# A change to a kernel

A Trainium2 kernel in Tile. Each change is traced through the code before it is run; then its result is given, and at the end why.

## The inputs

From the reference program:

~~~python
D_MODEL = 1024
BATCH = 1
SEQ = 1024
DEPTH = 1
DEC_BATCH = 8
DEC_SEQ = 1
PAST_LEN = 8192
PAGE_SIZE = 128
S5_WIDTH = D_MODEL // 2
S5_GROUP = 16
S5_GROUPS = S5_WIDTH // S5_GROUP
S5_STATE = 64
DT_MIN = 1e-3
DT_MAX = 1e-1
RWKV_HEAD = 64
RWKV_WIDTH = D_MODEL // 2
RWKV_HEADS = RWKV_WIDTH // RWKV_HEAD
W_LORA = 64
A_LORA = 64
G_LORA = 128
N_SHIFT = 3 * RWKV_WIDTH + W_LORA + A_LORA + G_LORA
RWKV_SPLITS = (RWKV_WIDTH, 2 * RWKV_WIDTH, 3 * RWKV_WIDTH, 3 * RWKV_WIDTH + W_LORA, 3 * RWKV_WIDTH + W_LORA + A_LORA)
N_IN = S5_WIDTH + N_SHIFT + 2 * D_MODEL
D_FF = 128 * ((8 * D_MODEL // 3 + 127) // 128)
N_MOD = 9
NORM_EPS = 1e-6
GN_EPS = 64e-5
kernel_name = 'hybrid_s5_rwkv7_macaron_adaln_step'
_first_inputs = setup_inputs
_narrow_inputs = setup_inputs
~~~

The reference program's inputs, by name, type and shape:

~~~text
x_prompt: float32 [1, 1024, 1024]
x_sample: float32 [8, 1, 1024]
c_prompt: float32 [1, 1024]
c_sample: float32 [8, 1024]
state_s5_re: float32 [8, 32, 64]
state_s5_im: float32 [8, 32, 64]
state_wkv: float32 [8, 8, 64, 64]
state_shift: float32 [8, 1792]
w_ada: float32 [1024, 9216]
b_ada: float32 [9216]
g_ffn1: float32 [1024]
g_mix: float32 [1024]
g_ffn2: float32 [1024]
g_final: float32 [1024]
ffn1_w1: float32 [1024, 2816]
ffn1_w3: float32 [1024, 2816]
ffn1_w2: float32 [2816, 1024]
ffn2_w1: float32 [1024, 2816]
ffn2_w3: float32 [1024, 2816]
ffn2_w2: float32 [2816, 1024]
w_in: float32 [1024, 4352]
mu_shift: float32 [1792]
s5_lam_re: float32 [32, 64]
s5_lam_im: float32 [32, 64]
s5_log_dt: float32 [32]
s5_b_re: float32 [32, 64, 16]
s5_b_im: float32 [32, 64, 16]
s5_c_re: float32 [32, 16, 64]
s5_c_im: float32 [32, 16, 64]
s5_d: float32 [512]
s5_glu_v: float32 [512, 1024]
s5_glu_g: float32 [512, 1024]
rwkv_w0: float32 [512]
rwkv_w2: float32 [64, 512]
rwkv_a0: float32 [512]
rwkv_a2: float32 [64, 512]
rwkv_g2: float32 [128, 512]
rwkv_k_k: float32 [512]
rwkv_k_a: float32 [512]
rwkv_r_k: float32 [8, 64]
rwkv_ln_w: float32 [512]
rwkv_ln_b: float32 [512]
rwkv_proj: float32 [512, 1024]
w_out: float32 [1024, 1024]
~~~

## The kernel

This version passes the check below. Parts that the changes do not touch are left out, as marked.

~~~python
import math
from contextlib import ExitStack
from itertools import cycle
import numpy as np
import concourse.bacc as bacc
import concourse.bass as bass
import concourse.tile as tile
from concourse import mybir
from concourse.bass_utils import run_bass_kernel_spmd
F32 = mybir.dt.float32
F32R = mybir.dt.float32r
I32 = mybir.dt.int32
U32 = mybir.dt.uint32
AF = mybir.ActivationFunctionType
ALU = mybir.AluOpType
AX = mybir.AxisListType
PSUM = bass.MemoryType.PSUM
DRAM = bass.MemoryType.DRAM
P = 128
D = 1024
KD = D // P
NP = 1024
NB = 8
T = NP + NB
CH = T // 3
LP = NP - 2 * CH
FF = 2816
NF = FF // P
NORM_EPS = 1e-6
GN_EPS = 64e-5
HS = (slice(0, 64), slice(64, 128))
CF = (("ident", P), ("ones", P), ("bones", P), ("su", 64), ("ui", 64), ("up", P), ("i64", 64))
CF_W = sum(w for _, w in CF)
def host_consts():
# ... lines 35 to 49 left out
    return np.ascontiguousarray(cf)
def cs(c):
    return slice(c * CH, (c + 1) * CH)
class Net:
    def __init__(self, tc, ins, outs, ctx):
        self.tc = tc
        self.nc = tc.nc
        self.i = ins
        self.o = outs
        self.io = {**ins, **outs}
        self.ctx = ctx
        self.n = 0
        self.gates = {}
        self.a = {}
    def nm(self, s):
        self.n += 1
        return f"{s}_{self.n}"
    def pool(self, ctx, name, bufs=1, space=None, side=None):
        kw = dict(name=name, bufs=bufs)
        if space is not None:
            kw["space"] = space
        if space is not DRAM:
            kw["reuse_waits"] = "tile"
        if side is not None:
            kw["side"] = side
        return ctx.enter_context(self.tc.tile_pool(**kw))
    def t(self, pool, shape, tag, dt=F32, bufs=None):
        kw = {} if bufs is None else {"bufs": bufs}
        return pool.tile(list(shape), dt, name=self.nm(tag), tag=tag, **kw)
# ... lines 79 to 97 left out
    def split(self, hi, lo, src):
        nc = self.nc
        nc.scalar.copy(hi, src)
        nc.vector.tensor_sub(lo, src, hi.bitcast(F32))
    def wload(self, *srcs, pool=None):
        nc = self.nc
        wp, (nr, nw) = pool or self.wp
# ... lines 105 to 115 left out
    def wcols(self, w, j, n=P):
        return self.wload(w[:, j * n:(j + 1) * n].rearrange("(k p) f -> p k f", p=P))
    def dense(self, terms, c, cols=None):
        nc = self.nc
        cols = cs(c) if cols is None else cols
        n = cols.stop - cols.start
        pt = self.t(self.pp, [P, n], next(self.banks))
        last = len(terms) - 1
        for q, (wh, wl, xh, xl) in enumerate(terms):
            nc.tensor.matmul(pt, wh, xh[:, cols], start=q == 0, stop=False)
            nc.tensor.matmul(pt, wh, xl[:, cols], start=False, stop=False)
            nc.tensor.matmul(pt, wl, xh[:, cols], start=False, stop=q == last)
        return pt
    def tr(self, out, in_):
        k = in_.shape[0]
        self.nc.tensor.transpose(out, in_, self.ident[:k, :k])
# ... lines 132 to 144 left out
        pt = self.t(self.pp, [P, KD, 9], "mm")
# ... lines 146 to 149 left out
        pt = self.t(self.pp, [P, 104], "mm")
# ... lines 151 to 161 left out
        pt = self.t(self.pp, [P, 512], "ada")
# ... lines 163 to 181 left out
    def norm_params(self, q, ks):
        nc = self.nc
        a = self.a[q]
        n = ks.stop - ks.start
        sc = self.mod[:, 24 * q + 8 + ks.start:24 * q + 8 + ks.stop, :]
        nc.vector.scalar_tensor_tensor(
            a[:, ks, :], sc, 1.0, self.gn[:, 8 * q + ks.start:8 * q + ks.stop].unsqueeze(2).to_broadcast([P, n, 9]),
            op0=ALU.add, op1=ALU.mult)
    def gate_params(self, q, mul):
        nc = self.nc
        if q not in self.gates:
            g = self.gates[q] = self.t(self.cp, [P, 8, 9], f"modG{q}")
            nc.vector.tensor_scalar(g, self.mod[:, 24 * q + 16:24 * q + 24, :], mul, None, op0=ALU.mult)
        return self.gates[q]
    def rsqrt(self, pt, scale, eps_col, pool, floor=None, n=CH, m=P, tmp=None):
        nc = self.nc
        sfx = "" if n == CH else str(n)
# ... lines 199 to 220 left out
        pt = self.t(self.pp, [P, CH], tag)
# ... lines 222 to 247 left out
    def norm_steps(self, h, q, pool, params=True):
        self.a[q] = self.t(self.cp, [P, 8, 9], f"modA{q}")
        if params:
            self.norm_params(q, slice(0, 8))
        rs = {}
        def scale(c, tag):
            rs[c] = self.rstd_chunk(h, c, pool, tag)
        return scale, lambda c, xh, xl: self.norm_apply(h, q, c, rs.pop(c), xh, xl, pool)
    def resid(self, h, hin, pt, g, d, c):
        nc = self.nc
        np_ = LP if c == 2 else CH
        c0 = c * CH
        nc.vector.scalar_tensor_tensor(
            h[d][:, c0:c0 + np_], pt[:, :np_], g[:, d, 0:1], hin[d][:, c0:c0 + np_],
            op0=ALU.mult, op1=ALU.add)
        if c == 2:
            tm = self.t(self.cp, [P, NB], "resid_s", bufs=4)
            nc.vector.tensor_mul(tm, pt[:, LP:], g[:, d, 1:9])
            nc.vector.tensor_add(h[d][:, NP:], tm, hin[d][:, NP:])
    def ffn(self, h, q, w1, w3, w2, xh, xl, gp, groups, hooks=None, wp2=None, wide=None):
        nc = self.nc
        def hidden(a1, a3, gh, gl, c):
            p1 = self.dense([(a1[0][:, k], a1[1][:, k], xh[k], xl[k]) for k in range(KD)], c)
            p3 = self.dense([(a3[0][:, k], a3[1][:, k], xh[k], xl[k]) for k in range(KD)], c)
            s = self.t(gp, [P, CH], "silu", bufs=2)
            nc.scalar.activation(s, p1, AF.Silu)
            nc.vector.tensor_mul(s, s, p3)
            self.split(gh[:, cs(c)], gl[:, cs(c)], s)
            if hooks is not None:
                next(hooks, None)
        def out(b, gt, c):
            g = self.gate_params(q, 0.5)
            for d in range(KD):
                ds_ = slice(d * P, (d + 1) * P)
                p2 = self.dense([(b[e][0][:, ds_], b[e][1][:, ds_], *gt[e]) for e in range(len(gt))], c)
                self.resid(h, h, p2, g, d, c)
        tiles = lambda: [self.t(gp, [P, T], tg, F32R, bufs=3) for tg in ("gh", "gl")]
        load2 = lambda fs: [self.wload(w2[f * P:(f + 1) * P, :], pool=wp2) for f in fs]
        for fs in groups:
            aw, gt, b = {}, {}, None
            for step in wide or ("H.0", "H.1", "O0", "O1", "O2"):
                if callable(step):
                    step()
                elif step[0] == "O":
                    b = b or load2(fs)
                    out(b, [gt[e] for e in range(len(fs))], int(step[1]))
                else:
                    cc, e = step[1:].split(".")
                    for e in (range(len(fs)) if e == "*" else (int(e),)):
                        if e not in aw:
                            aw[e] = self.wcols(w1, fs[e]), self.wcols(w3, fs[e])
                            gt[e] = tiles()
                        for c in (range(3) if cc == "" else (int(cc),)):
                            hidden(*aw[e], *gt[e], c)
# ... lines 302 to 393 left out
    def cmul(self, ore, oim, are, aim, bre, bim, t1, eng=None):
        e = eng or self.nc.vector
        e.tensor_mul(ore, are, bre)
        e.tensor_mul(t1, aim, bim)
        e.tensor_sub(ore, ore, t1)
        e.tensor_mul(oim, are, bim)
        e.tensor_mul(t1, aim, bre)
        e.tensor_add(oim, oim, t1)
# ... lines 402 to 417 left out
        pt = self.t(self.pp, [P, 3, 16], "ada")
# ... lines 419 to 530 left out
    def s5_quarter(self, qd, X, Xs, us, Z, h0, zs, dbc, pool, tag):
# ... lines 532 to 553 left out
        S = self.t(pool, [P, 4, 2, 144], "q_S")
        for gp in range(4):
# ... lines 556 to 561 left out
        R = self.t(pool, [P, 4, 2, P], "q_R")
# ... lines 563 to 571 left out
        for gp in range(4):
# ... lines 573 to 575 left out
        H = self.t(pool, [P, 4, 2, P + 1], "q_H")
# ... lines 577 to 621 left out
    def s5_mix(self, X, usT, zout, pool, tag="mm"):
        nc, v, i = self.nc, self.nc.vector, self.i
        self.s5_fin = self.t(pool, [P, 2, 16], "s5_fin", bufs=1)
        self.s5_xs = self.t(pool, [P, 2, NB, 16], "s5_xs", bufs=1)
        dbc = self.t(pool, [P, 512], "s5_dbc", bufs=1)
        nc.scalar.dma_start(dbc, i["s5_d"].rearrange("(o c) -> o c", o=1).to_broadcast([P, 512]))
        h0 = self.t(pool, [P, 2, NB, 16], "s5_h0", bufs=1)
        for z, nm in enumerate(("state_s5_re", "state_s5_im")):
            hr = self.t(pool, [P, P], "s5_hr", bufs=1)
            nc.scalar.dma_start(hr, i[nm].rearrange("b (gp g2) n -> (b gp) (g2 n)", g2=2))
            pt = self.t(self.pp, [P, P], tag)
            self.tr(pt, hr)
            v.tensor_copy(h0[:, z].rearrange("p b g -> p (b g)"), pt)
        Xs = self.t(pool, [16, 8, 8, 16], "s5_Xs", bufs=1)
        nc.gpsimd.memset(Xs, 0.0)
        us2 = self.t(pool, [P, 4, 16], "s5_us2", bufs=1)
        v.memset(us2, 0.0)
        pt = self.t(self.pp, [NB, 512], tag)
        for ct in range(4):
            self.tr(pt[:, ct * P:(ct + 1) * P], usT[:, ct, :])
        us = self.t(pool, [16, 2, 512], "s5_us", bufs=1)
        v.tensor_copy(us[0:NB, 0, :], pt)
        v.tensor_copy(us2[:, :, 8:16], usT)
        pt = self.t(self.pp, [16, 512], tag)
        for ct in range(4):
            self.tr(pt[:, ct * P:(ct + 1) * P], us2[:, ct, :])
        v.tensor_copy(us[:, 1, :], pt)
        zs = self.t(pool, [NB, 512], "s5_zs", bufs=1)
        Z = self.t(pool, [P, 8, 512], "s5_Z", bufs=1)
        for qd in range(4):
            self.s5_quarter(qd, X, Xs, us, Z, h0, zs, dbc, pool, tag)
        for ct in range(4):
            z = self.t(pool, [P, T], "s5_z", bufs=1)
            for hf in range(2):
                pt = self.t(self.pp, [P, 4, P], tag)
                for q in range(4):
                    self.tr(pt[:, q, :], Z[:, hf * 4 + q, ct * P:(ct + 1) * P])
                nc.scalar.copy(z[:, 0:NP].rearrange("p (q t) -> p t q", t=8)[:, hf * 4:hf * 4 + 4, :], pt)
            pt = self.t(self.pp, [P, NB], tag)
            self.tr(pt, zs[:, ct * P:(ct + 1) * P])
            v.tensor_copy(z[:, NP:], pt)
            zout(ct, z)
        for z, (a, b) in enumerate((("s5_re_prompt", "s5_re_sample"), ("s5_im_prompt", "s5_im_sample"))):
            pt = self.t(self.pp, [P, 2, P], tag)
            self.tr(pt[:16, 0, :], self.s5_fin[:, z, :])
            self.tr(pt[:, 1, :], self.s5_xs[:, z].rearrange("p b g -> p (b g)"))
            so = self.t(pool, [P, 2, P], "s5_so", bufs=1)
            v.tensor_copy(so[:16, 0, :], pt[:16, 0, :])
            v.tensor_copy(so[:, 1, :], pt[:, 1, :])
            nc.sync.dma_start(self.o[a].rearrange("o (gp g2) n -> (o gp) (g2 n)", g2=2), so[:16, 0, :])
            nc.sync.dma_start(self.o[b].rearrange("b (gp g2) n -> (b gp) (g2 n)", g2=2), so[:, 1, :])
    def rw_init(self, rows, keep, tag):
        nc, v, i = self.nc, self.nc.vector, self.i
        for q, nm in enumerate(("rwkv_w0", "rwkv_a0", "rwkv_k_k", "rwkv_k_a", "rwkv_ln_w", "rwkv_ln_b")):
            nc.sync.dma_start(rows[4 * q:4 * q + 4, :], i[nm].rearrange("(p c) -> p c", c=P))
        nc.sync.dma_start(rows[24:28, :], i["rwkv_r_k"].rearrange("(p h) c -> p (h c)", h=2))
        pt = self.t(self.pp, [P, 28], tag)
        self.tr(pt, rows)
        vec = self.t(keep, [P, 32], "rw_vec")
        v.tensor_copy(vec[:, 0:28], pt)
        v.tensor_scalar(vec[:, 28:32], vec[:, 12:16], -1.0, 1.0, op0=ALU.mult, op1=ALU.add)
        self.rv = {n: vec[:, 4 * q:4 * q + 4] for q, n in
                   enumerate(("w0", "a0", "kk", "ka", "lnw", "lnb", "rk", "ka1"))}
        wa2 = self.t(keep, [P, 2, 512], "rw_wa2")
        nc.gpsimd.memset(wa2, 0.0)
        nc.sync.dma_start(wa2[0:64, 0, :], i["rwkv_w2"])
        nc.sync.dma_start(wa2[64:128, 1, :], i["rwkv_a2"])
        g2 = self.t(keep, [P, 512], "rw_g2")
        nc.sync.dma_start(g2, i["rwkv_g2"])
        self.wa2, self.g2w = wa2, g2
    def rw_clear(self, pool):
        nc = self.nc
        zero = self.t(pool, [64, 4, 64], "kf", bufs=2)
        nc.gpsimd.memset(zero, 0.0)
        for tri in self.sInv:
            for x in tri[1:]:
                for h in range(2):
                    nc.sync.dma_start(self.inv_half(x, h), zero)
    def rw_lora(self, wad, gd):
        nc = self.nc
        nc.scalar.activation(wad[0:64, :], wad[0:64, :], AF.Tanh)
        nc.scalar.activation(gd, gd, AF.Sigmoid)
        self.wad, self.sgd = wad, gd
    @staticmethod
    def inv_half(x, h):
        return x.rearrange("(j h r) -> j h r", j=4, h=2)[:, h, 0:4096].rearrange("j (p c) -> p j c", c=64)
    @staticmethod
    def inv_diag(x):
        return x.rearrange("(q r) -> q r", r=1040)[:, 0:1024].rearrange("q (t s) -> q t s", s=64)[:, :, 0:16]
# ... lines 711 to 713 left out
        nc.scalar.activation(sw, sw, AF.Tanh, scale=0.5 * math.exp(-0.5))
# ... lines 715 to 726 left out
    def rw_part(n):
        pp, qd = divmod(n, 8)
        return slice(128 * qd, 128 * qd + 128), [(2 * pp + a, slice(128 * a, 128 * a + 128)) for a in range(2)]
    def rw_prep(self, n, pool):
# ... lines 731 to 733 left out
        new = lambda tag, bufs=1: self.t(pool, [P, 256], tag, bufs=bufs)
# ... lines 735 to 737 left out
        pt = self.t(self.pp, [P, 2, 256], "sv")
# ... lines 739 to 749 left out
        c3 = lambda x: x.rearrange("p (c t) -> p c t", t=64)
        def scan(dst):
            def f(e, r):
                v.memset(dst[:, :, 0:1], 1.0)
                v.tensor_mul(dst[:, :, 1:65], c3(e), c3(r))
                for c in range(4):
                    v.tensor_tensor_scan(dst[:, c, 1:65], dst[:, c, 1:65], zero, 1.0, op0=ALU.mult, op1=ALU.add)
            return f
# ... lines 758 to 771 left out
    def rw_solve(self, n, q, pool):
        nc, v, gp = self.nc, self.nc.vector, self.nc.gpsimd
        qd = n % 8
        tok, pairs = self.rw_part(n)
        opp = HS[::-1]
# ... lines 777 to 780 left out
        R = self.t(pool, [P, 4, 2, 64], "R", bufs=2)
        W = self.t(pool, [P, 4, 2, 2, 64], "W", bufs=3)
# ... lines 783 to 806 left out
        for h, (hs, op, pm) in enumerate(zip(HS, opp, pms)):
            nc.scalar.copy(At[hs], pm[hs, :, 0])
            v.tensor_mul(W[op, :, 0, h], pm[op, :, 0], mk(self.k["su"][op], 64))
            v.tensor_mul(W[:, :, 1, h], pm[:, :, 1], mk(self.k["ui"], P))
        Au = []
        sA, sX, sY = self.sInv[n % 2]
        for h, hs in enumerate(HS):
            nc.sync.dma_start(self.inv_half(sA, h), At[hs])
        qa = self.t(pool, [32, 16, 16], "qa")
# ... lines 816 to 828 left out
        X, Y = (self.t(pool, [P, 4, 64], tag, bufs=2) for tag in ("Xs", "Ys"))
        for z, (dr, t) in enumerate(((sX, X), (sY, Y))):
            nc.sync.dma_start(self.inv_diag(dr), qx[:, z])
            for h, hs in enumerate(HS):
                nc.sync.dma_start(t[hs], self.inv_half(dr, h))
        for z in range(2):
            au = self.t(pool, [P, 4, 64], f"Au{z}")
            gp.tensor_mul(au, At, mk(self.k["up"][:, 64 * z:64 * z + 64], P))
            Au.append(au)
        return dict(W=W, rs=rs, bk=bk, Au=Au, X=X, Y=Y, r=r, dT=dT)
    def rw_quad(self, n, q, sv, pool):
        nc, v = self.nc, self.nc.vector
        tok, pairs = self.rw_part(n)
        opp = HS[::-1]
        vv = self.t(pool, [P, 256], "vq", bufs=2)
        for p, ts in pairs:
            nc.sync.dma_start(vv[:, ts], self.mix_src(p, 2, tok))
        vx = self.t(pool, [P, 5, 64], "vx", bufs=2)
        nc.gpsimd.memset(vx[HS[0], 0], 0.0)
        nc.gpsimd.memset(vx[HS[1], 4], 0.0)
        vxf = vx.rearrange("p c t -> p (c t)")
        for p, ts in pairs:
            nc.sync.dma_start(vxf[HS[0], 64 + ts.start:64 + ts.stop], self.mix_src(p, 2, tok)[HS[0]])
            nc.sync.dma_start(vxf[HS[1], ts], self.mix_src(p, 2, tok)[HS[1]])
        pk = self.t(self.pp, [P, 4, P], "qd")
        for j in range(4):
            self.tr(pk[:, j], sv["bk"][:, j])
        WS = self.t(pool, [P, 4, P], "WS", bufs=2)
        nc.scalar.copy(WS, pk)
        pv = self.t(self.pp, [P, 4, P], "qd")
        for j in range(4):
            self.tr(pv[:, j], vxf[:, 64 * j:64 * j + P])
        SUV = self.t(pool, [P, 4, 2, 2, 64], "SUV", bufs=2)
        for h, (hs, op) in enumerate(zip(HS, opp)):
            nc.scalar.copy(SUV[op, :, h], pv[op, :, hs].unsqueeze(2).to_broadcast([64, 4, 2, 64]))
        rk = self.t(pool, [P, 256], "rk")
        for p, ts in pairs:
            v.scalar_tensor_tensor(rk[:, ts], sv["r"][:, ts], self.rv["rk"][:, p:p + 1], q["kp"][:, ts],
                                   op0=ALU.mult, op1=ALU.mult)
        pb = self.t(self.pp, [P, 256], "qd")
        nc.tensor.matmul(pb, self.k["bones"], rk, start=True, stop=True)
        bon = self.t(pool, [P, 256], "bon", bufs=2)
        v.tensor_mul(bon, pb, vv)
        X, Y = sv["X"], sv["Y"]
        i64 = self.k["i64"].unsqueeze(1).to_broadcast([P, 4, 64])
        def prod(l, r, to=HS):
            pt = self.t(self.pp, [P, 4, 64], "qd")
            for j in range(4):
                for hs, t in zip(HS, to):
                    nc.tensor.matmul(pt[t, j], l[hs, j], r[hs, j], start=True, stop=True)
            return pt
        for z in range(2):
            Pm = self.t(pool, [P, 4, 64], "Pm")
            v.tensor_add(Pm, prod(sv["Au"][z], X), i64)
            if z == 0:
                X2 = self.t(pool, [P, 4, 64], "X2")
                nc.scalar.copy(X2, prod(Y, Pm))
                X = X2
            Y2 = self.t(pool, [P, 4, 64], f"Y{z}", bufs=1 + z)
            nc.scalar.copy(Y2, prod(Pm, Y, opp if z else HS))
            Y = Y2
        return dict(W=sv["W"], WS=WS, rs=sv["rs"], Y=Y, SUV=SUV, dT=sv["dT"], bon=bon)
    def rw_chain(self, m, nxt, pool):
        nc, v = self.nc, self.nc.vector
        py = self.t(self.pp, [P, 2, 4, 64], "y")
        pc = self.t(self.pp, [P, 4, 2, 64], "ch")
        mm = nc.tensor.matmul
        SUV, W, WS, Y, rs = (m[x] for x in ("SUV", "W", "WS", "Y", "rs"))
        hh = list(zip(range(2), HS, HS[::-1]))
        for c in range(2):
            px, pu, ps = (pc[:, (3 * c + k) % 4] for k in range(3))
            js = ((0, c), (1, 2 + c))
            both = lambda x: x.rearrange("p (a c) t -> p c a t", a=2)[:, c]
            for a, j in js:
                for h, hs, op in hh:
                    mm(px[op, a], W[:, j, 0, h], SUV[:, j, h, 0], start=True, stop=True)
            x0 = self.t(pool, [P, 2, 64], "x0", bufs=2)
            nc.scalar.copy(x0, px)
            for a, j in js:
                for h, hs, op in hh:
                    mm(pu[hs, a], Y[op, j], x0[op, a], start=True, stop=True)
            v.tensor_copy(both(SUV[HS[0], :, 0, 1]), pu[HS[0]])
            nc.scalar.copy(both(SUV[HS[1], :, 1, 1]), pu[HS[1]])
            for a, j in js:
                for h, hs, op in hh:
                    mm(ps[hs, a], WS[:, j, hs], SUV[:, j, h, 1], start=True, stop=True)
            for a, j in js:
                for h, hs, op in hh:
                    dst = SUV[hs, j + 1, h, 0] if c == 0 else nxt(a, h, hs)
                    v.scalar_tensor_tensor(dst, SUV[hs, j, h, 0], m["dT"][hs, a, c:c + 1], ps[hs, a],
                                           op0=ALU.mult, op1=ALU.add)
            for a, j in js:
                for h, hs, op in hh:
                    mm(py[hs, 0, j], W[:, j, 1, h], SUV[:, j, h, 1], start=True, stop=False)
                for h, hs, op in hh:
                    mm(py[hs, 0, j], rs[hs, j], SUV[hs, j, h, 0], start=False, stop=True)
        return py
    def rw_tail(self, n, py, bon, pool):
# ... lines 927 to 938 left out
        v.tensor_mul(y, y, bc(self.rsqrt(s2, 1.0 / 64, 1, pool, n=4)))
        pt, pg = (py[:, z].rearrange("p j t -> p (j t)") for z in (1, 0))
        for j in range(4):
            for hs in HS:
                nc.tensor.matmul(py[hs, 1, j], y[hs, j], self.ident[hs, hs], start=True, stop=True)
        o = self.t(pool, [P, 256], "t_o", bufs=2)
        for p, ts in pairs:
            v.tensor_scalar(o[:, ts], pt[:, ts], self.rv["lnw"][:, p:p + 1], self.rv["lnb"][:, p:p + 1],
                            op0=ALU.mult, op1=ALU.add)
        v.tensor_add(o, o, bon)
        for p, ts in pairs:
            nc.tensor.matmul(pg[:, ts], self.g2w[:, p * P:(p + 1) * P], self.sgd[:, tok], start=True, stop=True)
        v.tensor_mul(o, o, pg)
        for p, ts in pairs:
            nc.sync.dma_start(self.sO[p][:, tok], o[:, ts])
    def rw_run(self, pool):
        nc, v = self.nc, self.nc.vector
        q, sv, mq = {}, {}, {}
        def quad(n):
            mq[n] = self.rw_quad(n, q.pop(n), sv.pop(n), pool)
            if n % 8 == 0:
                for h, hs in enumerate(HS):
                    for a in range(2):
                        v.memset(mq[n]["SUV"][hs, 2 * a, h, 0], 0.0)
        for s in range(-5, 16):
            if s + 1 == 0:
                quad(0)
            if s >= 0:
                if s < 15:
                    quad(s + 1)
                if s % 8 < 7:
                    nxt = lambda a, h, hs: mq[s + 1]["SUV"][hs, 2 * a, h, 0]
                else:
                    so = self.t(pool, [P, 2, 64], "So", bufs=2)
                    nxt = lambda a, h, hs: so[hs, a]
                py = self.rw_chain(mq[s], nxt, pool)
                last = mq[s]["dT"][:, :, 2:3]
                self.rw_tail(s, py, mq.pop(s)["bon"], pool)
                if s % 8 == 7:
                    v.tensor_mul(so, so, last.to_broadcast([P, 2, 64]))
                    pt = self.t(self.pp, [P, 2, 64], "ch")
                    for hs in HS:
                        for a in range(2):
                            nc.tensor.matmul(pt[hs, a], so[hs, a], self.ident[hs, hs], start=True, stop=True)
                    so = self.t(pool, [P, 2, 64], "So", bufs=2)
                    v.tensor_copy(so, pt)
                    for a, (p, _) in enumerate(self.rw_part(s)[1]):
                        nc.sync.dma_start(self.o["wkv_prompt"][0, 2 * p:2 * p + 2].rearrange("h i j -> (h i) j"), so[:, a])
            if 0 <= s + 3 < 16:
                sv[s + 3] = self.rw_solve(s + 3, q[s + 3], pool)
            if s + 5 < 16:
                q[s + 5] = self.rw_prep(s + 5, pool)
    def rw_sample_vectors(self, pool, tag="sv"):
        nc, v = self.nc, self.nc.vector
        smp = slice(NP, T)
# ... lines 994 to 999 left out
        for w, dst in enumerate((r, kf, vv)):
# ... lines 1001 to 1003 left out
        pt = ps([P, 2, 4, NB])
# ... lines 1005 to 1032 left out
    def rw_sample(self, pool, keep, tag="mm"):
# ... lines 1034 to 1041 left out
        S = []
# ... lines 1043 to 1054 left out
        for ib in range(2):
# ... lines 1056 to 1067 left out
            v.tensor_add(si, si, x)
            for ih, hs in enumerate(HS):
                c0 = 2048 * ih + 1024 * ib
                nc.sync.dma_start(st("wkv_sample")[:, c0:c0 + 1024], si[hs].rearrange("p i j -> p (i j)"))
            v.tensor_mul(x, si, row(4))
            v.reduce_sum(yr[:, i16], x, axis=AX.X)
        sy = self.sS.rearrange("r c -> (r c)")[0:4096].rearrange("(r c) -> r c", c=64)
        for ih, hs in enumerate(HS):
            nc.sync.dma_start(sy[:, 32 * ih:32 * ih + 32], yr[hs])
        yo = self.t(pool, [32, P], "smo", bufs=1)
        nc.sync.dma_start(yo, sy.rearrange("(r h) c -> r (h c)", h=2))
        pt = ps([P, 32])
# ... lines 1080 to 1083 left out
        pt = ps([P, NB, 4])
        nc.tensor.matmul(fl(pt), self.k["bones"], fl(tmp), start=True, stop=True)
        v.tensor_mul(bon, pt, vv)
        pt = ps([P, NB, 4])
        nc.tensor.matmul(fl(pt), self.k["bones"], fl(y), start=True, stop=True)
        v.scalar_tensor_tensor(y, pt, -1.0 / 64, y, op0=ALU.mult, op1=ALU.add)
        v.tensor_mul(tmp, y, y)
        pt = ps([P, 32])
# ... lines 1092 to 1096 left out
        pt = ps([P, 4, NB])
# ... lines 1098 to 1103 left out
    def mix_init(self, pool, sp):
        nc, v, i = self.nc, self.nc.vector, self.i
        mu = self.t(pool, [P, 14], "mu")
        shT = self.t(pool, [P, 14, NB], "shT")
        last = self.t(pool, [P, 14, 9], "last")
        self.mu, self.shT, self.last = mu, shT, last
        self.edge = self.t(pool, [P, 14], "edge")
        rows = self.t(sp, [14, P], "mu_rows")
        nc.scalar.dma_start(rows, i["mu_shift"].rearrange("(j c) -> j c", c=P))
        sh = self.t(sp, [NB * 14, P], "sh_rows")
        nc.scalar.dma_start(sh, i["state_shift"].rearrange("b (j c) -> (b j) c", c=P))
        pt = self.t(self.pp, [P, (NB + 1) * 14], "ada")
        self.tr(pt[:, 0:14 * NB], sh)
        self.tr(pt[:, 14 * NB:], rows)
        v.tensor_copy(mu, pt[:, 14 * NB:])
        v.tensor_copy(shT, pt[:, 0:14 * NB].rearrange("p (b j) -> p j b", j=14))
    def rwkv_tiles(self, js, xh, xl, pool, dst=None, after=None):
        nc, v = self.nc, self.nc.vector
        ws = [self.wcols(self.i["w_in"], 4 + j) for j in js]
        for c in range(3):
            for j, w in zip(js, ws):
                pt = self.dense([(w[0][:, k], w[1][:, k], xh[k], xl[k]) for k in range(KD)], c)
                cur = self.t(pool, [P, CH + 1], "gate")
                if c == 0:
                    v.memset(cur[:, 0:1], 0.0)
                else:
                    v.tensor_copy(cur[:, 0:1], self.edge[:, j:j + 1])
                nc.scalar.copy(cur[:, 1:], pt)
                if c < 2:
                    v.tensor_copy(self.edge[:, j:j + 1], cur[:, CH:])
                to = (dst or {}).get(j)
                d = self.t(pool, [P, CH + 1], "gate")[:, 0:CH] if to is None else to[:, cs(c)]
                n = LP if c == 2 else CH
                v.tensor_sub(d[:, 0:n], cur[:, 0:n], cur[:, 1:n + 1])
                if c == 2:
                    v.tensor_sub(d[:, LP:], self.shT[:, j, :], cur[:, LP + 1:])
                    v.tensor_copy(self.last[:, j, :], cur[:, LP:])
                v.scalar_tensor_tensor(d, d, self.mu[:, j:j + 1], cur[:, 1:], op0=ALU.mult, op1=ALU.add)
                if to is None:
                    nc.sync.dma_start(self.sMix[j][:, cs(c)], d)
            if after is not None:
                after(c)
    def shift_out(self, pool):
        nc = self.nc
        for j in range(0, 14, 2):
            so = self.t(pool, [P, CH + 1], "gate")[0:9, 0:256]
            pt = self.t(self.pp, [9, 2, P], "mm")
            for q in range(2):
                self.tr(pt[:, q, :], self.last[:, j + q, :])
            nc.scalar.copy(so.rearrange("b (j c) -> b j c", c=P), pt)
            nc.sync.dma_start(self.o["shift_prompt"][:, j * P:(j + 2) * P], so[0:1])
            nc.sync.dma_start(self.o["shift_sample"][:, j * P:(j + 2) * P], so[1:9])
    def s5_in(self, xh, xl, X, usT, pool):
        nc, v = self.nc, self.nc.vector
        ws = []
        for q in range(4):
            src = self.i["w_in"][q * 256:(q + 1) * 256, 0:512].rearrange("(k p) f -> p k f", p=P)
            hi, lo = self.wload(src)
            ws += [(hi[:, 0], lo[:, 0]), (hi[:, 1], lo[:, 1])]
        def proj(cols):
            pt = self.t(self.pp, [P, 512], "mm")
            for k in range(KD):
                a, b = xh[k][:, cols], xl[k][:, cols]
                nc.tensor.matmul(pt, a, ws[k][0], start=k == 0, stop=False)
                nc.tensor.matmul(pt, a, ws[k][1], start=False, stop=False)
                nc.tensor.matmul(pt, b, ws[k][0], start=False, stop=k == KD - 1)
            return pt
        for s in range(8):
            pt = proj(slice(s, NP, 8))
            nc.scalar.copy(X[:, :, s, :], pt.rearrange("p (g c) -> p g c", c=16))
        pt = proj(slice(T - P, T))
        us = self.t(pool, [P, 512], "s5_us", bufs=1)
        v.tensor_copy(us, pt)
        pq = self.t(self.pp, [P, 4, P], "mm")
        for ct in range(4):
            self.tr(pq[:, ct, :], us[:, ct * P:(ct + 1) * P])
        v.tensor_copy(usT, pq[:, :, P - NB:])
    def gate_tiles(self, js, xh, xl, pool, after=None):
        nc = self.nc
        ws = [self.wcols(self.i["w_in"], 18 + j) for j in js]
        for c in range(3):
            for j, w in zip(js, ws):
                pt = self.dense([(w[0][:, k], w[1][:, k], xh[k], xl[k]) for k in range(KD)], c)
                g = self.t(pool, [P, CH + 1], "gate")[:, 0:CH]
                nc.scalar.activation(g, pt, AF.Sigmoid)
                nc.sync.dma_start(self.sGate[j][:, cs(c)], g)
            if after is not None:
                after(c)
    def glu_tile(self, d, z, pool, pool2=None):
        nc, v = self.nc, self.nc.vector
        col = lambda nm: self.i[nm][:, d * P:(d + 1) * P].rearrange("(k p) f -> p k f", p=P)
        hi, lo = self.wload(col("s5_glu_v"), col("s5_glu_g"))
        for c in range(3):
            pg = self.dense([(hi[:, 4 + k], lo[:, 4 + k], *z[k]) for k in range(4)], c)
            sg = self.t(pool, [P, CH + 1], "gate")[:, 0:CH]
            with self.tc.high_priority(offset=30000):
                nc.scalar.activation(sg, pg, AF.Sigmoid)
            pv = self.dense([(hi[:, k], lo[:, k], *z[k]) for k in range(4)], c)
            ga = self.t(pool2 or pool, [P, CH + 1], "gate")[:, 0:CH]
            nc.sync.dma_start(ga, self.sGate[d][:, cs(c)])
            with self.tc.high_priority(offset=30000):
                v.tensor_mul(sg, sg, pv)
            (nc.gpsimd if pool2 else v).tensor_mul(sg, sg, ga)
            (nc.gpsimd if pool2 else nc.sync).dma_start(self.sMs[d][:, cs(c)], sg)
    def merge(self, h, o, mtile, pools, wp2, before, after):
        nc, v = self.nc, self.nc.vector
        g = self.gate_params(1, 1.0)
        for grp in range(4):
            ms = []
            ds2 = (2 * grp, 2 * grp + 1)
            for d in ds2:
                hi, lo = self.wload(self.i["rwkv_proj"][:, d * P:(d + 1) * P].rearrange("(k p) f -> p k f", p=P))
                mh, ml = mtile(d), mtile(d)
                for c in range(3):
                    gb, m5 = (self.t(pool, [P, CH + 1], "gate")[:, 0:CH] for pool in pools)
                    nc.sync.dma_start(gb, self.sGate[8 + d][:, cs(c)])
                    nc.sync.dma_start(m5, self.sMs[d][:, cs(c)])
                    pt = self.dense([(hi[:, k], lo[:, k], *o[k]) for k in range(4)], c)
                    v.tensor_mul(gb, gb, pt)
                    v.tensor_add(gb, gb, m5)
                    self.split(mh[:, cs(c)], ml[:, cs(c)], gb)
                ms.append((mh, ml))
                if grp == 0 and d == 0:
                    before()
            b = [self.wload(self.i["w_out"][d * P:(d + 1) * P, :], pool=wp2) for d in ds2]
            for c in range(3):
                for d in range(KD):
                    ds_ = slice(d * P, (d + 1) * P)
                    p2 = self.dense([(b[e][0][:, ds_], b[e][1][:, ds_], *ms[e]) for e in range(2)], c)
                    self.resid(h, h, p2, g, d, c)
                if grp == 3:
                    after(c)
class PsumTags:
    def __init__(self, net, ctx, name, bufs):
        self.pool = net.pool(ctx, name, 1, PSUM)
        self.bufs = bufs
    def tile(self, shape, dt, name=None, tag=None):
        return self.pool.tile(shape, dt, name=name, tag=tag, bufs=self.bufs[tag])
def hybrid_step(tc, ins, outs):
    with ExitStack() as ctx:
        N = Net(tc, ins, outs, ctx)
        nc = tc.nc
        N.consts()
        N.dp = N.pool(ctx, "scratch", 1, DRAM)
        N.sMix = [N.t(N.dp, [P, T], f"sMix{j}") for j in range(12)]
        N.sGate = [N.t(N.dp, [P, T], f"sGate{j}") for j in range(16)]
        N.sMs = [N.t(N.dp, [P, T], f"sMs{j}") for j in range(8)]
        N.sInv = [[N.t(N.dp, [32 * 1040], f"sInv{j}{z}") for z in range(3)] for j in range(2)]
        N.sS = N.t(N.dp, [64, 384], "sS")
# ... lines 1253 to 1256 left out
        def xtiles(side):
            return [N.t(xp, [P, T], f"x{side}", F32R, bufs=8) for _ in range(8)]
        s1, bg, nm = ExitStack(), ExitStack(), ExitStack()
        N.wp = N.pool(s1, "w1"), (2, 3)
        N.banks = cycle(["mm"])
        N.pp = PsumTags(N, s1, "pp1", {"mm": 6, "ada": 2})
        hp = N.pool(s1, "h1")
        h = [N.t(hp, [P, T], f"h{k}") for k in range(KD)]
        ml = N.pool(ctx, "mixv", side="right")
        adap = N.pool(bg, "ada", 6, side="right")
        xh, xl = xtiles("a"), xtiles("b")
        lp, np_ = N.pool(nm, "ld", 1, side="right"), N.pool(nm, "nm1", side="right")
        gp = N.pool(s1, "g1")
        w123 = lambda n: [ins[f"ffn{n}_w{j}"] for j in (1, 3, 2)]
        groups = [(f, f + 1) for f in range(0, NF, 2)]
        N.ada_init(lp)
        N.load_x(h, 0, lp)
        scale, apply = N.norm_steps(h, 0, np_, params=False)
        for hf in range(2):
            for _ in N.ada_steps([hf * 512, 1024 + hf * 512], adap):
                pass
            N.norm_params(0, slice(4 * hf, 4 * hf + 4))
            if hf == 0:
                scale(0, "mm")
                N.load_x(h, 1, lp)
        def chunk(c):
            def f():
                if c == 2:
                    N.load_x(h, 2, lp)
                scale(c, "mm")
                apply(c, xh, xl)
            return f
        def background():
            for _ in range(3):
                yield
            for q, _ in enumerate(N.ada_steps([2048, 2560], adap)):
                if q % 3 == 2:
                    yield
            for r in range(3):
                yield from N.ada_steps([3072 + 2048 * r + 512 * q for q in range(4)], adap)
            N.mix_init(ml, s5p)
            yield from N.s5_prep(s5p)
        hooks = background()
        apply(0, xh, xl)
        N.ffn(h, 0, *w123(1), xh, xl, gp, groups[:1], hooks, wide=(
            "H0.0", chunk(1), "H1.0", chunk(2), "H2.0", "H.1", "O0", "O1", "O2"))
        nm.close()
        s5p = N.pool(bg, "s5p", side="right")
        N.ffn(h, 0, *w123(1), xh, xl, gp, groups[1:-1], hooks)
        for _ in hooks:
            pass
        bg.close()
        s2 = ExitStack()
        mp = N.pool(s2, "mix", 4, side="right")
        w2 = N.pool(s2, "w2", side="right"), (1, 2)
        scale, apply = N.norm_steps(h, 1, N.pool(s1, "nm2"))
        N.ffn(h, 0, *w123(1), xh, xl, gp, groups[-1:], wide=(
            "H.*", "O0", "O1", lambda: scale(0, "ada"), "O2", lambda: apply(0, xh, xl), lambda: scale(1, "ada")))
        N.mix_src = lambda p, w, tok: N.sMix[w * 4 + p][:, tok]
        N.wp = w2
        def late(c):
            if c == 0:
                apply(1, xh, xl)
                scale(2, "ada")
            elif c == 1:
                apply(2, xh, xl)
                for k in range(KD):
                    nc.sync.dma_start(sH[k], h[k])
        N.rwkv_tiles((4, 0), xh, xl, mp, after=late)
        s1.close()
        wl = N.pool(s2, "lora", side="right")
        wad = N.t(wl, [P, T], "wad")
        gd = N.t(wl, [P, T], "gd")
        with ExitStack() as st:
            N.pp = PsumTags(N, st, "pp2", {"mm": 4, "s5": 4})
            with ExitStack() as s5:
                sp = N.pool(s5, "s5")
                X = N.t(sp, [P, 32, 8, 16], "s5_X")
                usT = N.t(sp, [P, 4, NB], "s5_usT")
                with ExitStack() as s5w:
                    N.wp = N.pool(s5w, "w5"), (2, 5)
                    N.rwkv_tiles((12, 13), xh, xl, mp, {12: wad, 13: gd})
                    N.rw_lora(wad, gd)
                    N.rw_init(N.t(mp, [P, CH + 1], "gate")[0:28, 0:P], wl, "mm")
                    N.s5_in(xh, xl, X, usT, N.pool(s5w, "s5i"))
                    N.wp = w2
                N.s5_mix(X, usT, lambda ct, z: nc.sync.dma_start(sZ[ct], z), N.pool(s5, "s5m"), "s5")
            for q in (8, 5, 1, 9, 6, 2, 10):
                N.rwkv_tiles((q,), xh, xl, mp)
        sp = ExitStack()
        N.pp = PsumTags(N, sp, "pp3", {"mm": 2, "sv": 2, "qd": 2, "ch": 1, "y": 1})
        with ExitStack() as st:
            rp = N.pool(st, "rw")
            N.rw_clear(rp)
            mark = tc.tile_snap_priority()
            for q in (7, 3, 11):
                N.rwkv_tiles((q,), xh, xl, mp)
            with tc.high_priority(offset=tc.tile_snap_priority() - mark + 10000):
                N.rw_run(rp)
        for j in range(14):
            N.gate_tiles((j,), xh, xl, mp)
            if j == 1:
                N.shift_out(mp)
        def reload(tiles, src, c):
            for k in range(4):
                raw = N.t(mp, [P, CH + 1], "gate")[:, 0:CH]
                nc.sync.dma_start(raw, src[k][:, cs(c)])
                N.split(tiles[2 * k][:, cs(c)], tiles[2 * k + 1][:, cs(c)], raw)
        def reload_z(c):
            with tc.high_priority(offset=30000):
                reload(xh, sZ, c)
        N.banks = cycle(["mm", "sv", "mm", "qd"])
        N.gate_tiles((14, 15), xh, xl, mp, reload_z)
        z, o = (list(zip(x[0::2], x[1::2])) for x in (xh, xl))
        for d in range(2):
            N.glu_tile(d, z, mp)
        sp.close()
        N.banks = cycle(["mm"])
        N.pp = PsumTags(N, ctx, "pp4", {"mm": 7, "sm": 1})
        mg = N.pool(s2, "mg", 4, side="right")
        for c in range(2):
            reload(xl, sO, c)
        with ExitStack() as st:
            N.rw_sample_vectors(wl, "sm")
            N.rw_sample(N.pool(st, "sm", side="right"), wl, "sm")
        for d in range(2, KD):
            N.glu_tile(d, z, mp, mg)
        reload(xl, sO, 2)
        w3 = N.pool(ctx, "w3"), (1, 2)
        hp = N.pool(ctx, "h3")
        h = [N.t(hp, [P, T], f"h3{k}") for k in range(KD)]
        load_h = lambda: [nc.sync.dma_start(h[k], sH[k]) for k in range(KD)]
        with ExitStack() as nm:
            scale, apply = N.norm_steps(h, 2, N.pool(nm, "nm3"))
            with ExitStack() as st:
                m3 = N.pool(st, "m3", 4)
                mt = lambda d: N.t(xp, [P, T], "xa", F32R, bufs=8) if d < 6 else N.t(m3, [P, T], "m3", F32R)
                N.merge(h, o, mt, (mp, mg), w3, load_h, lambda c: scale(0, "sm") if c == 1 else None)
            s2.close()
            xh, xl = xtiles("b"), xtiles("a")
            apply(0, xh, xl)
            scale(1, "sm")
            N.wp = N.pool(ctx, "wF2", side="right"), (2, 4)
            N.ffn(h, 2, *w123(2), xh, xl, N.pool(nm, "g20"), groups[:1], wp2=w3, wide=(
                "H0.*", lambda: apply(1, xh, xl), lambda: scale(2, "sm"), "H1.*", lambda: apply(2, xh, xl), "H2.*",
                "O0", "O1", "O2"))
        gp = N.pool(ctx, "g2")
        N.ffn(h, 2, *w123(2), xh, xl, gp, groups[1:-1], wp2=w3)
        fp = N.pool(ctx, "fin")
        gf = N.t(fp, [P, D], "gf")
        nc.sync.dma_start(gf, ins["g_final"].rearrange("(o c) -> o c", o=1).to_broadcast([P, D]))
        fin = lambda c: lambda: N.final_out(h, c, fp, gf)
        N.ffn(h, 2, *w123(2), xh, xl, gp, groups[-1:], wp2=w3, wide=(
            "H0.*", "H1.*", "O0", "H2.0", fin(0), "H2.1", "O1", fin(1), "O2", fin(2)))
_OUTS = (
    ("y_prompt", (1, NP, D)), ("y_sample", (NB, 1, D)),
    ("s5_re_prompt", (1, 32, 64)), ("s5_im_prompt", (1, 32, 64)),
    ("wkv_prompt", (1, 8, 64, 64)), ("shift_prompt", (1, 1792)),
    ("s5_re_sample", (NB, 32, 64)), ("s5_im_sample", (NB, 32, 64)),
    ("wkv_sample", (NB, 8, 64, 64)), ("shift_sample", (NB, 1792)),
)
def kernel(**inputs):
    arrays = {n: np.ascontiguousarray(a) for n, a in inputs.items()}
    arrays["k_cf"] = host_consts()
    nc = bacc.Bacc("TRN2", target_bir_lowering=False, num_devices=1)
    ins = {n: nc.dram_tensor(n, a.shape, mybir.dt.from_np(a.dtype), kind="ExternalInput").ap()
           for n, a in arrays.items()}
    outs = {n: nc.dram_tensor(n, s, F32, kind="ExternalOutput").ap() for n, s in _OUTS}
    with tile.TileContext(nc) as tc:
        hybrid_step(tc, ins, outs)
    res = run_bass_kernel_spmd(nc, [arrays], core_ids=[0])
    r = res.results[0]
    return tuple(np.asarray(r[n]) for n, _ in _OUTS)
~~~

## The check

Each version is built for the chip and then run in the instruction-level simulator with its race detector on. The run must end, and the outputs must be finite and agree with the reference within bounds. A version can fail by a data race, a semaphore race, a deadlock, NaN or inf, wrong values, a read of memory that it has not written, or a refusal by the build. The simulator fills memory that was never written with NaN and refuses most reads of bytes that still belong to an earlier tile. Tile gives a tile its slot at its first write; tiles of one tag take their slots in the order in which the code first writes them, while other ready work may be reordered; a deadlock over slots is found when the kernel is built.

## Change 1, to the kernel above

~~~diff
--- before.py
+++ after.py
@@ -1117,36 +1117,37 @@
         self.tr(pt[:, 14 * NB:], rows)
         v.tensor_copy(mu, pt[:, 14 * NB:])
         v.tensor_copy(shT, pt[:, 0:14 * NB].rearrange("p (b j) -> p j b", j=14))
-    def rwkv_tiles(self, js, xh, xl, pool, dst=None, after=None):
+    def rwkv_tiles(self, js, xh, xl, pool, dst=None, after=None, offset=0):
         nc, v = self.nc, self.nc.vector
         ws = [self.wcols(self.i["w_in"], 4 + j) for j in js]
         for c in range(3):
             for j, w in zip(js, ws):
                 pt = self.dense([(w[0][:, k], w[1][:, k], xh[k], xl[k]) for k in range(KD)], c)
-                cur = self.t(pool, [P, CH + 1], "gate")
-                if c == 0:
-                    v.memset(cur[:, 0:1], 0.0)
-                else:
-                    v.tensor_copy(cur[:, 0:1], self.edge[:, j:j + 1])
-                nc.scalar.copy(cur[:, 1:], pt)
-                if c < 2:
-                    v.tensor_copy(self.edge[:, j:j + 1], cur[:, CH:])
-                to = (dst or {}).get(j)
-                d = self.t(pool, [P, CH + 1], "gate")[:, 0:CH] if to is None else to[:, cs(c)]
-                n = LP if c == 2 else CH
-                v.tensor_sub(d[:, 0:n], cur[:, 0:n], cur[:, 1:n + 1])
-                if c == 2:
-                    v.tensor_sub(d[:, LP:], self.shT[:, j, :], cur[:, LP + 1:])
-                    v.tensor_copy(self.last[:, j, :], cur[:, LP:])
-                v.scalar_tensor_tensor(d, d, self.mu[:, j:j + 1], cur[:, 1:], op0=ALU.mult, op1=ALU.add)
-                if to is None:
-                    nc.sync.dma_start(self.sMix[j][:, cs(c)], d)
+                with self.tc.high_priority(offset=offset):
+                    cur = self.t(pool, [P, CH + 1], "gate")
+                    if c == 0:
+                        v.memset(cur[:, 0:1], 0.0)
+                    else:
+                        v.tensor_copy(cur[:, 0:1], self.edge[:, j:j + 1])
+                    nc.scalar.copy(cur[:, 1:], pt)
+                    if c < 2:
+                        v.tensor_copy(self.edge[:, j:j + 1], cur[:, CH:])
+                    to = (dst or {}).get(j)
+                    d = self.t(pool, [P, CH + 1], "gate")[:, 0:CH] if to is None else to[:, cs(c)]
+                    n = LP if c == 2 else CH
+                    v.tensor_sub(d[:, 0:n], cur[:, 0:n], cur[:, 1:n + 1])
+                    if c == 2:
+                        v.tensor_sub(d[:, LP:], self.shT[:, j, :], cur[:, LP + 1:])
+                        v.tensor_copy(self.last[:, j, :], cur[:, LP:])
+                    v.scalar_tensor_tensor(d, d, self.mu[:, j:j + 1], cur[:, 1:], op0=ALU.mult, op1=ALU.add)
+                    if to is None:
+                        nc.sync.dma_start(self.sMix[j][:, cs(c)], d)
             if after is not None:
                 after(c)
     def shift_out(self, pool):
         nc = self.nc
         for j in range(0, 14, 2):
-            so = self.t(pool, [P, CH + 1], "gate")[0:9, 0:256]
+            so = self.t(pool, [P, CH], "silu", bufs=2)[0:9, 0:256]
             pt = self.t(self.pp, [9, 2, P], "mm")
             for q in range(2):
                 self.tr(pt[:, q, :], self.last[:, j + q, :])
@@ -1196,13 +1197,11 @@
         for c in range(3):
             pg = self.dense([(hi[:, 4 + k], lo[:, 4 + k], *z[k]) for k in range(4)], c)
             sg = self.t(pool, [P, CH + 1], "gate")[:, 0:CH]
-            with self.tc.high_priority(offset=30000):
-                nc.scalar.activation(sg, pg, AF.Sigmoid)
+            nc.scalar.activation(sg, pg, AF.Sigmoid)
             pv = self.dense([(hi[:, k], lo[:, k], *z[k]) for k in range(4)], c)
             ga = self.t(pool2 or pool, [P, CH + 1], "gate")[:, 0:CH]
             nc.sync.dma_start(ga, self.sGate[d][:, cs(c)])
-            with self.tc.high_priority(offset=30000):
-                v.tensor_mul(sg, sg, pv)
+            v.tensor_mul(sg, sg, pv)
             (nc.gpsimd if pool2 else v).tensor_mul(sg, sg, ga)
             (nc.gpsimd if pool2 else nc.sync).dma_start(self.sMs[d][:, cs(c)], sg)
     def merge(self, h, o, mtile, pools, wp2, before, after):
@@ -1311,7 +1310,7 @@
         w2 = N.pool(s2, "w2", side="right"), (1, 2)
         scale, apply = N.norm_steps(h, 1, N.pool(s1, "nm2"))
         N.ffn(h, 0, *w123(1), xh, xl, gp, groups[-1:], wide=(
-            "H.*", "O0", "O1", lambda: scale(0, "ada"), "O2", lambda: apply(0, xh, xl), lambda: scale(1, "ada")))
+            "H0.*", "H1.*", "O0", lambda: scale(0, "ada"), "H2.*", lambda: apply(0, xh, xl), "O1", lambda: scale(1, "ada"), "O2"))
         N.mix_src = lambda p, w, tok: N.sMix[w * 4 + p][:, tok]
         N.wp = w2
         def late(c):
@@ -1342,7 +1341,7 @@
                     N.wp = w2
                 N.s5_mix(X, usT, lambda ct, z: nc.sync.dma_start(sZ[ct], z), N.pool(s5, "s5m"), "s5")
             for q in (8, 5, 1, 9, 6, 2, 10):
-                N.rwkv_tiles((q,), xh, xl, mp)
+                N.rwkv_tiles((q,), xh, xl, mp, offset=30000)
         sp = ExitStack()
         N.pp = PsumTags(N, sp, "pp3", {"mm": 2, "sv": 2, "qd": 2, "ch": 1, "y": 1})
         with ExitStack() as st:
@@ -1350,13 +1349,11 @@
             N.rw_clear(rp)
             mark = tc.tile_snap_priority()
             for q in (7, 3, 11):
-                N.rwkv_tiles((q,), xh, xl, mp)
+                N.rwkv_tiles((q,), xh, xl, mp, offset=30000)
             with tc.high_priority(offset=tc.tile_snap_priority() - mark + 10000):
                 N.rw_run(rp)
         for j in range(14):
             N.gate_tiles((j,), xh, xl, mp)
-            if j == 1:
-                N.shift_out(mp)
         def reload(tiles, src, c):
             for k in range(4):
                 raw = N.t(mp, [P, CH + 1], "gate")[:, 0:CH]
@@ -1402,6 +1399,7 @@
                 "O0", "O1", "O2"))
         gp = N.pool(ctx, "g2")
         N.ffn(h, 2, *w123(2), xh, xl, gp, groups[1:-1], wp2=w3)
+        N.shift_out(gp)
         fp = N.pool(ctx, "fin")
         gf = N.t(fp, [P, D], "gf")
         nc.sync.dma_start(gf, ins["g_final"].rearrange("(o c) -> o c", o=1).to_broadcast([P, D]))
~~~

### Trace

1. The diff in order:
 - `rwkv_tiles` gains `offset=0`. Its evacuation code (`cur`, `d`, edge, `last`, store to `sMix`) goes under `high_priority(offset=offset)`. Tag "gate", 4 slots in `mp`.
 - `shift_out` takes `so` as `[P, CH]` of tag "silu", `bufs=2`, instead of "gate".
 - `glu_tile` drops two `high_priority` wrappers around the sigmoid and the multiply by `pv`.
 - The last `ffn` group of the first FFN gets a new `wide` list: H0.*, H1.*, O0, scale(0), H2.*, apply(0), O1, scale(1), O2. It touches the weight slots of pool "w1", PSUM tags "mm" and "ada", `gh`/`gl`, and `xh`/`xl`.
 - Ten `rwkv_tiles` calls pass `offset=30000`.
 - `shift_out(mp)` after gate tile 1 is removed, and `shift_out(gp)` is added after the middle groups of the second FFN.

2. `rwkv_tiles` under priority. Could the raised priority break data order? The chain is `nc.scalar.copy(cur[:, 1:], pt)`, then the edge copy, then `d`, then the store. Every operand is a tile, so the dependencies travel with the tiles. For c=0 the edge column is the memset. For c=1 and c=2 it is `self.edge[:, j:j + 1]`, written by the previous chunk's `v.tensor_copy(self.edge..., cur[:, CH:])`. Slots of "gate" are taken in code order, two per chunk out of four, and `cur` and `d` depend only on `pt` and older tiles. A changed priority adds no operand and removes no dependency. Closed.

3. `rw_run` against offset 30000. It reads `sMix` through `self.mix_src`, rows 7, 3 and 11 included, and those are DRAM tiles written by the three preceding calls. Read-after-write on them is tracked whatever the priority. Closed.

4. `shift_out` at its new place. Is `self.last` still alive? It comes from `ml = N.pool(ctx, "mixv", side="right")`, which lives until the end, and all 14 j columns are written at c == 2: js (4,0), (12,13), the seven and the three give 14 tiles. `gp` is then pool "g2". Its "silu" tag is `[P, CH]`, 344 columns of F32, and `[0:9, 0:256]` fits. `N.pp` is "pp4" with "mm": 7 slots, and `[9, 2, P]` is 1 KiB, within one bank. ScalarE may read PSUM and write SBUF. The seven trips use the two slots alternately, each released by its two stores. The trips stand between the middle groups' last hidden steps and the last group's first, and no tile in them waits on a later one. Closed.

5. `glu_tile`: two wrappers go. The tile order (`pg`, `sg`, `pv`, `ga`) is unchanged, and the tag cycles "mm", "sv", "mm", "qd" stay. The removed blocks carry no waits, only priority. Closed.

6. The `wide` list, data first. Does `apply(0, xh, xl)` overwrite columns that are still needed? It writes chunk 0 of `xh`/`xl`; H0.* read that chunk earlier, and H2.* reads chunk 2. `scale(0, "ada")` follows O0, which finishes h for columns 0 to 343. `scale(1, "ada")` follows O1. `late(0)` then does `apply(1)` and `scale(2)` after O2. Values are in order.

7. The `wide` list, weight slots. How many weight pairs are alive? At this call `self.wp` is still `N.pool(s1, "w1"), (2, 3)`, since `N.wp = w2` comes after it, and `wp2` is None, so `load2` uses the same pool. `wload` unpacks `wp, (nr, nw)`; its body is left out. Other uses fix what the second number counts: `w3` with (1, 2) carries two `load2` results held together, "w5" with (2, 5) carries the four of `s5_in`, and "wF2" with (2, 4) runs "H0.*", "H1.*", "H2.*" with `w3` apart for the outputs. So nw is the number of results of `wload` that can be held at once: 3 here.

8. Before the change, the step "H.*" has `cc == ""`. For e=0 it loads two results (w1, w3) and runs c=0,1,2. For e=1 it loads the third result into slot 2, and the fourth waits for slot 0, freed after hidden(e0, c2), which stands before it in the code. Three slots suffice. `load2` then takes slots freed by finished hidden steps, likewise without a later-standing reader.

9. After the change, by hand. Step "H0.*": `cc` is "0", e runs over 0 and 1.
 - e=0: `aw[0] = self.wcols(w1, fs[0]), self.wcols(w3, fs[0])` takes slots 0 and 1. hidden(e0, c0) writes two "mm" tiles, p1 and p3.
 - e=1: `aw[1]` takes slot 2 for its w1 part. Its w3 part is the fourth result and needs a slot.
 - The oldest slot holds `aw[0][0]`. Its readers are hidden(e0, c0), hidden(e0, c1) of step "H1.*" and hidden(e0, c2) of step "H2.*". It is released only after the last, which stands after O0 and scale(0) in the code.

10. Can the scheduler escape by running hidden(e0, c1) and hidden(e0, c2) first? In hidden(e1, c0), `p3 = self.dense([(a3[0][:, k], ...` needs the fourth result. Its `pt` is `self.t(self.pp, [P, n], next(self.banks))`, and `N.banks` is `cycle(["mm"])`. The p1 and p3 of hidden(e0, c1) are later "mm" tiles, and tiles of one tag are first written in code order. They therefore wait for the p3 of hidden(e1, c0). That p3 waits for the fourth weight; the fourth weight waits for slot 0; slot 0 waits for hidden(e0, c2), behind the same "mm" order. That is a cycle. "mm" having 6 banks does not help, because order rather than space blocks it.

11. Could an earlier slot be free instead? At most three results are held, and slots 1 and 2 hold `aw[0][1]` and `aw[1][0]`, both also read in H1.* and H2.*. So none is free. Even with a fourth slot, step O0 calls `b = b or load2(fs)`, two more results in the same pool ahead of H2.*, for six held together against 3. The first group avoids this: "H0.0", "H1.0", "H2.0" finish e=0 before "H.1".

12. Is the slot count certain given the hidden body of `wload`? Only if nw meant something else could six results fit, and the uses in step 7 match nw as results held. The rule on slots used here comes from the stated slot order.

13. Forecast. The other hunks close: their data dependencies and shapes hold. The `wide` list makes four, then six, weight results live in a pool of three, with the "mm" first-write order forbidding the work that would free them. This does not depend on the schedule, and the build should find it as a deadlock over slots before any simulation.

Verdict before the run: it deadlocks (chance of passing: 4 in 100).

### Result

The version deadlocked.

~~~text
DeadlockException: Deadlock detected!
Tile wh_1310_8556 (needed by I-8559, InstTensorCopy from kernel.py::100) is waiting for a slot of tag 'wh' of pool 'w1' (bufs=3); all of that tag's slots are held by wh_1296_8481, wh_1299_8487, wh_1307_8550.
Tile wr_1326_8734 (needed by I-8737, InstDMACopy from kernel.py::113) is waiting for a slot of tag 'wr' of pool 'w1' (bufs=2); all of that tag's slots are held by wr_1309_8555, wr_1323_8728.
Tile wr_1632_10951 (needed by I-10954, InstDMACopy from kernel.py::113) is waiting for a slot of tag 'wr' of pool 'w2' (bufs=1); all of that tag's slots are held by wr_1620_10845.
Tile wh_1621_10846 (needed by I-10849, InstTensorCopy from kernel.py::100) is waiting for a slot of tag 'wh' of pool 'w2' (bufs=2); all of that tag's slots are held by wh_1400_9169, wh_1403_9175.
If the tiles on a line above must be live at the same time, raise bufs= for their tag or give some of them another tag.
  line 1423, in kernel: with tile.TileContext(nc) as tc:
~~~

## Trying a fix

Steps 9 to 11 found this fault: pool 'w1' has 3 'wh' slots, held by wh_1296_8481, wh_1299_8487 and wh_1307_8550, while wh_1310_8556 waits. Repair must finish e=0 before e=1's second weight and load the output weights elsewhere; w2 already exists with two results.

~~~diff
--- before.py
+++ after.py
@@ -1310,6 +1310,6 @@
         w2 = N.pool(s2, "w2", side="right"), (1, 2)
         scale, apply = N.norm_steps(h, 1, N.pool(s1, "nm2"))
-        N.ffn(h, 0, *w123(1), xh, xl, gp, groups[-1:], wide=(
-            "H0.*", "H1.*", "O0", lambda: scale(0, "ada"), "H2.*", lambda: apply(0, xh, xl), "O1", lambda: scale(1, "ada"), "O2"))
+        N.ffn(h, 0, *w123(1), xh, xl, gp, groups[-1:], wp2=w2, wide=(
+            "H.0", "H0.1", "H1.1", "O0", lambda: scale(0, "ada"), "H2.1", lambda: apply(0, xh, xl), "O1", lambda: scale(1, "ada"), "O2"))
         N.mix_src = lambda p, w, tok: N.sMix[w * 4 + p][:, tok]
         N.wp = w2
~~~

Step "H.0" releases the first two of the 3 results before the fourth is loaded, and "H2.1" needs only the e=1 pair. The two output results fit w2 and are released after "O2", before the later rwkv_tiles loads need them. Chunk 0 is overwritten only after "H0.1". No pool grows. The remaining risk is a hidden fault in the priority hunks or the moved shift_out, or an unforeseen size in w2; both look small. Chance of passing: 88 in 100.

The patched version passed the check.

The run confirms that the new order builds and agrees in the simulator; it was not run on a chip. The patch cures the fault. It gives up `"H2.*"` after O0 for e=0. "Repair must ... load the output weights elsewhere" is too strong: only `"H2.1"` behind O0 asks for it, and with `"H2.1"` moved before O0, 'w1' would do. Finishing e=0 first is a must only while all four results share the three 'wh' slots of 'w1': the message also names raising `bufs=` or another tag, and whether 'w1' has room for either is not shown. "No pool grows" guesses at the left-out `wload`.

## Why change 1 failed

Weights held together must fit `bufs`, and a slot comes free only after its last reader, which first-write order of the PSUM tag can hold back. The first half is in the message; the second is the stated slot rule, as the message does not print the "mm" leg. Before the change, `"H.*"` ran each e through all its chunks before the next e and before O0.

The lines on `wr` and on 'w2' are likely followers of the first.

On a chip. The build stops while the instructions are being ordered, so no program exists and nothing reaches a chip.

The trace in hindsight. Steps 9 and 10 decided it, and both hold. Step 7 inferred the meaning of (2, 3) from other uses because `wload` is left out; the message's bufs=3 for `wh` and bufs=2 for `wr` confirm it and settle step 12's doubt. Step 6 rested on the left-out `norm_apply` for what `apply(0)` writes. Steps 2 to 5 were not tested by the first run, as the build stopped; the patched version passed with those hunks in place, though none was tested alone. Step 11's excess is absent from the patched version: at O0 'w1' holds the two results of e=1, and the two of `load2` lie in 'w2'.

To carry over. When a step list is reordered so that chunks run outside the weight index, count the weight tiles of a tag whose last reader stands later in the code against that tag's bufs, and check whether first-write order of the PSUM tag lets those readers run early.
